# A change to a kernel

A Trainium2 kernel in Tile for eight cores. Each change is traced through the code before it is run; then its result is given, and at the end why.

## The inputs

From the reference program:

~~~python
D_MODEL = 1024
BATCH = 1
SEQ = 256
DEPTH = 2
D_FF = 2816
CHUNK = 128
A_GROUPS = 4
A_GROUP_CH = 128
A_HALF = A_GROUPS * A_GROUP_CH
N_HEADS = 8
HEAD_DIM = 64
ATT_W = N_HEADS * HEAD_DIM
IDX_HEADS = 8
IDX_DIM = 64
TOPK_MAX = 256
Q_BLOCK = 128
ROPE_THETA = 10000.0
EPS = 1e-6
SPLIT_SIZES = (A_HALF, A_HALF, ATT_W, ATT_W, ATT_W, IDX_HEADS * IDX_DIM, IDX_DIM, IDX_HEADS, D_MODEL, D_MODEL)
SPLIT_POINTS = tuple(int(v) for v in np.cumsum(SPLIT_SIZES)[:-1])
N_IN = int(sum(SPLIT_SIZES))
kernel_name = "hybrid_gmlp_dsa_macaron"
_drawn_inputs = setup_float32
def setup_float32(seed: int = 0) -> dict:
    key = jax.random.key(0)
    ks = jax.random.split(key, 20)
    f32 = jnp.float32
    def nrm(k, shape, scale):
        return jax.random.normal(k, shape, f32) * scale
    def gain(k, shape):
        return 1.0 + 0.05 * jax.random.normal(k, shape, f32)
    return {
        "x": jax.random.normal(ks[0], (BATCH, SEQ, D_MODEL), f32),
        "ffn1_norm": gain(ks[1], (DEPTH, D_MODEL)),
        "ffn1_w_gu": nrm(ks[2], (DEPTH, D_MODEL, 2 * D_FF), D_MODEL ** -0.5),
        "ffn1_w_down": nrm(ks[3], (DEPTH, D_FF, D_MODEL), D_FF ** -0.5),
        "mix_norm": gain(ks[4], (DEPTH, D_MODEL)),
        "w_in": nrm(ks[5], (DEPTH, D_MODEL, N_IN), D_MODEL ** -0.5),
        "b_gate": nrm(ks[6], (DEPTH, 2 * D_MODEL), 0.02),
        "gmlp_ln_g": gain(ks[7], (DEPTH, A_HALF)),
        "gmlp_ln_b": nrm(ks[8], (DEPTH, A_HALF), 0.02),
        "gmlp_w_s": nrm(ks[9], (DEPTH, A_GROUPS, CHUNK, CHUNK), 0.5 * CHUNK ** -0.5),
        "gmlp_b_s": 1.0 + 0.1 * jax.random.normal(ks[10], (DEPTH, A_GROUPS, CHUNK), f32),
        "w_pa": nrm(ks[11], (DEPTH, A_HALF, D_MODEL), A_HALF ** -0.5),
        "w_pb": nrm(ks[12], (DEPTH, ATT_W, D_MODEL), ATT_W ** -0.5),
        "w_out": nrm(ks[13], (DEPTH, D_MODEL, D_MODEL), D_MODEL ** -0.5),
        "ffn2_norm": gain(ks[14], (DEPTH, D_MODEL)),
        "ffn2_w_gu": nrm(ks[15], (DEPTH, D_MODEL, 2 * D_FF), D_MODEL ** -0.5),
        "ffn2_w_down": nrm(ks[16], (DEPTH, D_FF, D_MODEL), D_FF ** -0.5),
        "final_norm": gain(ks[17], (D_MODEL,)),
    }
def setup_float32(seed=0):
    import zlib
    import numpy as np
    out = dict(_drawn_inputs(seed))
    spreads = {}
    factors = {'b_gate': 8.0, 'gmlp_ln_g': 5.261, 'gmlp_ln_b': 8.0}
    for name, (base, spread) in spreads.items():
        noise = np.random.default_rng([zlib.crc32(name.encode()), seed]).standard_normal(out[name].shape)
        drawn = base * np.exp(spread * noise) if base else spread * noise
        out[name] = __import__('jax').numpy.asarray(drawn.astype(out[name].dtype))
    for name, factor in factors.items():
        out[name] = (out[name] * factor).astype(out[name].dtype)
    return out
def setup_inputs():
    return {k: jnp.asarray(v).astype(jnp.bfloat16) for k, v in setup_float32(0).items()}
~~~

## The kernel

This version passes the check below. Parts that the changes do not touch are left out, as marked.

~~~python
from contextlib import ExitStack
import numpy as np
import ml_dtypes
from concourse import bass, mybir
BF = mybir.dt.bfloat16
F32 = mybir.dt.float32
AF = mybir.ActivationFunctionType
OP = mybir.AluOpType
AX = mybir.AxisListType
ALL = [list(range(8))]
C8 = ("core_a", "core_b", "hbm")
C4 = ("core_a", "core_b")
D, T, L, FF = 1024, 256, 2, 2816
FS = FF // 8
NEG = -1.0e30
SENT = -3.0e38
EPS = 1e-6
ATT = 64 ** -0.5
MT = [(0, 128), (128, 128), (256, 96)]
GC = 0.7978845608028654
GK = 0.044715
def input_shard_spec():
    return {
        "mix_norm": (None, C8),
# ... lines 25 to 36 left out
def _tables():
    bf = ml_dtypes.bfloat16
    p = np.arange(128)
    t = np.arange(T, dtype=np.float64)
    inv = 10000.0 ** (-(2.0 * (p % 32)) / 64.0)
    ang = inv[:, None] * t[None, :]
    cos = np.cos(ang)
    sin = np.sin(ang) * np.where((p % 64) < 32, -1.0, 1.0)[:, None]
    ident = np.eye(128)
    sel = np.zeros((128, 2, 8))
    for g in range(2):
        sel[p, g, g * 4 + p // 32] = 1.0
    cf = np.concatenate([cos, sin], axis=1).astype(np.float32)
    perm = np.zeros((128, 128))
    swap = (p // 64) * 64 + ((p % 64) + 32) % 64
    perm[swap, p] = 1.0
    delta = (p[:, None] % 32 == np.arange(32)[None, :]).astype(np.float64)
    tril = np.tril(np.ones((128, 128)))
    rep = np.zeros((128, 128))
    rep[p % 32, p] = 1.0
    ones = np.tile(np.array([[1.0 / D, 4.0 / D]]), (128, 1))
    cb = np.concatenate([ident, perm, delta, ones, tril, -rep, sel.reshape(128, 16)], axis=1).astype(bf)
    s = np.arange(T)
    cz = np.zeros((8, 32, T), bf)
    for r in range(8):
        tok = np.concatenate([c * 128 + r * 16 + np.arange(16) for c in range(2)])
        cz[r] = np.where(s[None, :] <= tok[:, None], 0.0, NEG).astype(bf)
    return cf, cb, cz
def kernel(tc, ins, outs):
    nc = tc.nc
    PE, DVE, ACT, POOL, SP = nc.tensor, nc.vector, nc.scalar, nc.gpsimd, nc.sync
    cf_np, cb_np, cz_np = _tables()
    cf_d = nc.inline_tensor(cf_np, name="cf_tab")
    cb_d = nc.inline_tensor(cb_np, name="cb_tab")
    cz_d = nc.inline_tensor(cz_np, name="cz_tab")
    out = outs[0]
# ... lines 73 to 75 left out
    ET = mybir.EngineType
    with ExitStack() as es:
        P = es.enter_context(tc.sbuf_pool(name="persist", bufs=1))
        WP = es.enter_context(tc.sbuf_pool(name="wts", bufs=2))
        W2 = es.enter_context(tc.sbuf_pool(name="work", bufs=2))
        PS = es.enter_context(tc.psum_pool(name="ps", bufs=2))
        es.enter_context(tc.manual_schedule(engines={ET.PE, ET.DVE, ET.Activation, ET.Pool, ET.SP}))
        def dep(inst, on):
            tc.add_manual_dep(inst.ins, on.ins.name, mybir.DependencyInfo(
                mybir.DependencyClass.Sync, mybir.DependencyReason.DATA), reason="pace")
        queue = []
        key = [None]
        def enq(cost, o, i, **kw):
            queue.append((cost, o, i, kw, key[0]))
        def need(*k):
            while any(q[4] == k for q in queue):
                pump(.01)
        def pump(budget, after=None):
            while queue and budget > 0:
                c, o, i, kw, _ = queue.pop(0)
                q = SP.dma_start(o, i, **kw)
                if after is not None:
                    dep(q, after)
                budget -= c
        wgu, wd, mw = {}, {}, [{} for _ in range(L)]
        def plan_gu(f, l, parts=(0, 1), step=2):
            if (f, l) not in wgu:
                wgu[f, l] = WP.tile([128, 8, 2, FS], BF, name="wgu")
            t = wgu[f, l]
            key[0] = ("gu", f, l)
            src = ins[f"ffn{f}_w_gu"][l].rearrange("(k p) (g c) -> p k g c", p=128, g=2)
            for q in parts:
                for kh in range(0, 8, step):
                    enq(.275 * step, t[:, kh:kh + step, q, :], src[:, kh:kh + step, q, bass.ds(pid_sp * FS, FS)])
        def plan_d(f, l, parts=(0, 1, 2)):
            if (f, l) not in wd:
                wd[f, l] = WP.tile([128, 3, D], BF, name="wd")
            t = wd[f, l]
            key[0] = ("d", f, l)
            src = ins[f"ffn{f}_w_down"][l]
            for j in parts:
                o, m = MT[j]
                enq(0.75, t[0:m, j, :], src[o:o + m, :])
        def w1(l, nm, shape, dt=BF):
            t = WP.tile(shape, dt, name=nm, bufs=1)
            mw[l][nm] = t
            key[0] = (nm, l)
            return t
        def plan_qk1(l):
            wi = ins["w_in"][l].rearrange("(k p) n -> p k n", p=128)
            t = w1(l, "qk1", [128, 8, 128])
            enq(.75, t[:, :, 0:64], wi[:, :, bass.ds(pid_sp * 64 + 2560, 64)])
            enq(.75, t[:, :, 64:128], wi[:, :, 3072:3136])
        def plan_wi(l):
            wi = ins["w_in"][l].rearrange("(k p) n -> p k n", p=128)
            t = w1(l, "wi", [128, 8, 8])
            enq(.45, t[:], wi[:, :, 3136:3144])
        def plan_qk2(l):
            wi = ins["w_in"][l].rearrange("(k p) n -> p k n", p=128)
            t = w1(l, "qk2", [128, 8, 128])
            enq(.75, t[:, :, 0:64], wi[:, :, bass.ds(pid_sp * 64 + 1024, 64)])
            enq(.75, t[:, :, 64:128], wi[:, :, bass.ds(pid_sp * 64 + 1536, 64)])
        def plan_vvu(l):
            wi = ins["w_in"][l].rearrange("(k p) n -> p k n", p=128)
            t = w1(l, "vvu", [128, 8, 192])
            enq(.75, t[:, :, 0:64], wi[:, :, bass.ds(pid_sp * 64 + 512, 64)])
            enq(.75, t[:, :, 64:128], wi[:, :, bass.ds(pid_sp * 64, 64)])
            enq(.75, t[:, :, 128:192], wi[:, :, bass.ds(pid_sp * 64 + 2048, 64)])
        def plan_g(l):
            wi = ins["w_in"][l].rearrange("(k p) n -> p k n", p=128)
            t = w1(l, "g", [128, 8, 2, 128])
            for j in range(2):
                for k in range(0, 8, 4):
                    enq(.75, t[:, k:k + 4, j, :], wi[:, k:k + 4, bass.ds(pid_sp * 128 + 3144 + j * 1024, 128)])
        def plan_small(l, pid=None):
            pid = pid_sp if pid is None else pid
            t = w1(l, "ws", [128, 128])
            enq(.2, t[:], ins["gmlp_w_s"][l, 0])
            t = w1(l, "bs", [128, 1])
            enq(.06, t[:], ins["gmlp_b_s"][l].rearrange("o p -> p o"), allow_slow_non_contiguous=True)
            t = w1(l, "lng", [128, 2, 64])
            enq(.1, t[:, 0, :], ins["gmlp_ln_g"][l:l + 1, :].broadcast_to([128, 64]))
            enq(.1, t[:, 1, :], ins["gmlp_ln_b"][l:l + 1, :].broadcast_to([128, 64]))
            t = w1(l, "bg", [128, 2])
            enq(.06, t[:], ins["b_gate"][l].rearrange("(j c) -> c j", j=2)[bass.ds(pid * 128, 128), :], allow_slow_non_contiguous=True)
        def plan_mix3(l):
            pa = w1(l, "pa", [64, 8, 128])
            enq(.75, pa[:], ins["w_pa"][l].rearrange("(r p) n -> p r n", p=64))
            pb = w1(l, "pb", [64, 8, 128])
            enq(.75, pb[:], ins["w_pb"][l].rearrange("(r p) n -> p r n", p=64))
            wo = w1(l, "wo", [128, 8, 128])
            wos = ins["w_out"][l].rearrange("(r p) n -> p r n", p=128)
            for k in range(0, 8, 4):
                enq(.75, wo[:, k:k + 4], wos[:, k:k + 4])
        xin = P.tile([128, 2, D], BF, name="xin")
        cb = P.tile([128, cb_np.shape[1]], BF, name="cb")
        identb, permb = cb[:, 0:128], cb[:, 128:256]
        delta32, onesb, trilb, nrepb = cb[:, 256:288], cb[:, 288:290], cb[:, 290:418], cb[:, 418:546]
        sel = cb[:, 546:562].rearrange("p (g h) -> p g h", g=2)
        g0 = P.tile([8, 128], BF, name="g0")
        SP.dma_start(xin[:, 0, :], ins["x"][0, 0:128, :])
        ACT.dma_start(cb[:, 0:128], cb_d[:, 0:128])
        ACT.dma_start(xin[:, 1, :], ins["x"][0, 128:256, :])
        ACT.dma_start(g0[:], ins["ffn1_norm"][0].rearrange("(k p) -> k p", p=128))
        plan_gu(1, 0)
        pump(99)
        ACT.dma_start(cb[:, 128:562], cb_d[:, 128:562])
        plan_d(1, 0)
        pump(99)
        xown = P.tile([128, 2, 128], BF, name="xown")
        SP.dma_start(xown[:], ins["x"][0].rearrange("(c p) f -> p c f", p=128)[:, :, bass.ds(pid_sp * 128, 128)])
        gains = P.tile([128, 7], BF, name="gains")
        cf = P.tile([128, cf_np.shape[1]], F32, name="cf")
        cosT, sinT = cf[:, 0:256], cf[:, 256:512]
        identf = P.tile([128, 128], F32, name="identf")
        czb = P.tile([32, T], BF, name="czb")
# ... lines 192 to 194 left out
        enq(.8, cf[:], cf_d[:, :])
        enq(.1, czb[:], cz_d[bass.ds(pid_sp, 1), :, :].rearrange("o p s -> (o p) s"))
        plan_qk2(0)
        pump(99)
        plan_vvu(0)
        warm_t = P.tile([128, 512], BF, name="warm")
        POOL.memset(warm_t[:], 0.0)
        warm_p = PS.tile([128, 512], F32, name="w", bufs=1)
        mhalf = P.tile([128, 2], F32, name="mhalf")
        qscale = P.tile([128, 1], F32, name="qscale")
        DVE.memset(qscale[0:64], -ATT)
        DVE.memset(qscale[64:128], 1.0)
        early_t = P.tile([1, 16], BF, name="early")
        DVE.tensor_copy(early_t[:], warm_t[0:1, bass.ds(pid_v * 16, 16)])
        DVE.memset(mhalf[:], -0.5)
        hids = [P.tile([128, 384], BF, name=f"hid{h}") for h in range(2)]
        for t in hids:
            POOL.memset(t[:, FS:384], 0.0)
        gainf = P.tile([128, 7], F32, name="gainf")
        gainh = P.tile([128, 7], F32, name="gainh")
        xT = P.tile([128, 2, 128], F32, name="xT")
        xTg = P.tile([128, 2, 128], F32, name="xTg")
        xgt = [P.tile([128, 8, 128], BF, name=f"xg{i}") for i in range(4)]
        NX = 6 * L
        ssg = [P.tile([128, 8, 1], F32, name=f"ssg{i}") for i in range(NX)]
        rst = [P.tile([128, 8, 128], BF, name=f"rs{i}") for i in range(4)]
        qx = P.tile([128, 8, 2, 16], BF, name="qx")
        qxa = P.tile([128, 8, 2, 16], BF, name="qxa")
        kag = P.tile([128, 8, T], BF, name="kag")
        vag = P.tile([128, 8, 128], BF, name="vag")
        lst = P.tile([128, 8, 4], F32, name="lst")
        uag = P.tile([64, 8, T], BF, name="uag")
        oag = [P.tile([64, 8, 4, 32], BF, name=f"oag{g}") for g in range(2)]
        zag = [P.tile([128, 8, 128], BF, name=f"zag{h}") for h in range(2)]
# ... lines 229 to 232 left out
        sems = list(cc.sems)
        def bcast(dst, src, dst_tile, repeat=None, rearrange=None, sizes=None):
            s = sems.pop(0)
            inc = cc.remote_dma_broadcast_einops(dst, src, remote_sem=s, repeat=repeat, rearrange=rearrange, sizes=sizes)
            cc.wait_inc(s, inc, acquire=[dst_tile[:]])
        act = ACT.activation
        cnt = [0]
        def warm(n, cols=512, after=None):
            for _ in range(n):
                i = PE.matmul(warm_p[:, 0:cols], warm_t[:, 0:128], warm_t[:, 0:cols], start=True, stop=True)
                if after is not None:
                    dep(i, after)
        def publish(h, ps, half, gi, final=False, hook=lambda: None):
            o = Src()
# ... lines 247 to 252 left out
            xb = W2.tile([128, 128], BF, name="xb", bufs=3)
            o.xb = DVE.scalar_tensor_tensor(xb[:], ps[:], gs[:, gi:gi + 1], xTg[:, h, :], OP.mult, OP.add)
            if final:
                pt = PS.tile([128, 128], BF, name="c")
                PE.transpose(pt[:], xb[:], identb)
                hook()
            else:
                bcast(o.x[:], xb[:], o.x, repeat="R p f -> S p R f")
            DVE.scalar_tensor_tensor(xT[:, h, :], ps[:], coef, xT[:, h, :], OP.mult, OP.add)
            o.sq = W2.tile([128, 128], BF, name="sq")
            act(o.sq[:], xT[:, h, :], AF.Square)
            if final:
                xb = W2.tile([128, 128], BF, name="xbT", bufs=2)
# ... lines 266 to 268 left out
        def publish2(o, tag="c"):
            p1 = PS.tile([128, 1], F32, name=tag, bufs=1 if tag == "b" else 2)
            PE.matmul(p1[:], o.sq[:], onesb[:, o.x4:o.x4 + 1], start=True, stop=True)
            ss = W2.tile([128, 1], F32, name="ss", bufs=3)
            DVE.tensor_scalar(ss[:], p1[:], (4.0 if o.x4 else 1.0) * EPS / 8, None, OP.add)
            n = o.n
            bcast(ssg[n][:], ss[:], ssg[n], repeat="R p f -> S p R f")
            def ssq():
                v = W2.tile([128, 1], F32, name="v", bufs=3)
                DVE.tensor_reduce(v[:], ssg[n][:, :, 0], AX.X, OP.add)
                return v
            o.ssq = ssq
        def regain(gnext):
            act(xTg[:], xT[:], AF.Copy, scale=gainf[:, gnext:gnext + 1])
        class Src:
            pass
        def rstd(o):
            v = o.ssq()
            r = W2.tile([128, 1], F32, name="r", bufs=4)
            POOL.tensor_tensor(r[:], v[:], mhalf[:, 0:1], OP.pow)
            return r
        def rbc(r, dst):
            ps = PS.tile([128, 128], F32, name="c")
            PE.matmul(ps[:], r[:].broadcast_to([128, 128]), identf, start=True, stop=True)
            act(dst, ps[:], AF.Copy)
        def ffn(f, l, S, gi, ri, final=False, pump0=0, pump1=(0, 0, 0), first=None, post=lambda: None, post2=None, pools=None):
            wg, w_d = wgu[f, l], wd[f, l]
            need("gu", f, l)
            st8 = [Src(), Src()]
            def dgr(h):
                o = st8[h]
                o.dg = W2.tile([128, 128], BF, name="dgr")
                DVE.tensor_scalar(o.dg[:], identb, o.r[:], o.r[:], OP.mult, OP.mult)
            def gmm(h):
                o = st8[h]
                o.pg = PS.tile([128, FS], F32, name="a")
                for k in range(8):
                    i = PE.matmul(o.pg[:], S[h].x[:, k, :], wg[:, k, 0, :], start=k == 0, stop=k == 7)
                    if k == 0:
                        first = i
                return first
            def umm(h, tag="b", mid=None):
                o = st8[h]
                o.pu = PS.tile([128, FS], F32, name=tag, bufs=1 if tag == "b" else 2)
                for k in range(8):
                    if mid and k == 4:
                        mid()
                    i = PE.matmul(o.pu[:], S[h].x[:, k, :], wg[:, k, 1, :], start=k == 0, stop=k == 7)
                return i
            def gate(h):
                o = st8[h]
                th = W2.tile([128, FS], BF, name="th")
                act(th[:], o.pg[:], AF.Tanh, scale=o.r[:])
                o.a = W2.tile([128, FS], F32, name="a")
                DVE.scalar_tensor_tensor(o.a[:], th[:], 1.0, o.pg[:], OP.add, OP.mult)
            def hid(h):
                o = st8[h]
                DVE.tensor_tensor(hids[h][:, 0:FS], o.pu[:], o.a[:], OP.mult)
            def tr(h, eng):
                o = st8[h]
                pt = PS.tile([128, 3, 128], F32, name="c")
                for j in range(3):
                    PE.matmul(pt[:, j, :], hids[h][:, j * 128:j * 128 + 128], o.dg[:], start=True, stop=True)
                o.hT = W2.tile([128, 3, 128], BF, name="hT")
                if eng is ACT:
                    act(o.hT[:], pt[:], AF.Copy)
                else:
                    DVE.tensor_copy(o.hT[:], pt[:])
            def down(h, q):
                o = st8[h]
                if q == 0:
                    o.st = W2.tile([128, 8, 128], BF, name="st")
                for fts, tag in (((0, 1, 2, 3), "d"),) if q == 0 else (((4, 5), "d"), ((6, 7), "c")):
                    pd = PS.tile([128, len(fts), 128], F32, name=tag)
# ... lines 343 to 345 left out
                    if tag == "c" or q == 0:
                        act(o.st[:, fts[0]:fts[-1] + 1, :], pd[:], AF.Copy)
                    else:
                        DVE.tensor_copy(o.st[:, fts[0]:fts[-1] + 1, :], pd[:])
# ... lines 350 to 353 left out
            def summ(h, hook=lambda: None):
                rr = rst[(ri * 2 + h) % 4]
                ps = PS.tile([128, 128], F32, name="c")
                for k in range(8):
                    i = PE.matmul(ps[:], identb, rr[:, k, :], start=k == 0, stop=k == 7)
                o = publish(h, ps, False, gi, final, hook)
                o.last = i
                return o
            st8[0].r = rstd(S[0])
            i = gmm(0)
            if not first:
                publish2(S[1])
            pump(min(pump0, 2), i)
            if first:
                st8[1].r = rstd(S[1])
# ... lines 369 to 403 left out
            post()
            if not post2:
                warm(2)
            o0 = summ(0)
            pump(pump1[2], o0.last)
            if not final:
                warm(3)
            o1 = summ(1, (lambda: publish2(o0, "b")) if final else (lambda: None))
            if not final:
                publish2(o0)
            if post2:
                post2()
                warm(2)
            return [o0, o1]
        def swap_w(l):
            m = mw[l]
            m["qk1s"] = WP.tile([128, 8, 128], BF, name="qk1s", bufs=1)
            sw = m["qk1s"][:].rearrange("p k (b h c) -> p (k b) h c", b=2, h=2)
            so = m["qk1"][:].rearrange("p k (b h c) -> p (k b) h c", b=2, h=2)
            for q in range(2):
                DVE.tensor_copy(sw[:, :, q, :], so[:, :, 1 - q, :])
        def setup(l):
            m = mw[l]
            for nm in ("ws", "bs", "lng", "bg"):
                need(nm, l)
            wm = W2.tile([128, 128], BF, name="wm")
            m["wm"] = wm
            rs = W2.tile([128, 1], F32, name="rs")
            DVE.scalar_tensor_tensor(wm[:], m["ws"][:], 1.0, trilb, OP.mult, OP.mult, accum_out=rs[:])
            m["bgf"] = WP.tile([128, 2], F32, name="bgf", bufs=1)
            DVE.tensor_scalar(m["bgf"][:], m["bg"][:], 0.5, None, OP.mult)
            DVE.tensor_scalar(rs[:], rs[:], 0.5, None, OP.mult)
            bsf = W2.tile([128, 1], F32, name="bsf")
            DVE.tensor_scalar(bsf[:], m["bs"][:], 0.5, None, OP.mult)
            m["gf"] = WP.tile([128, 64], F32, name="gf", bufs=1)
            DVE.tensor_scalar(m["gf"][:], m["lng"][:, 0, :], 0.5, None, OP.mult)
            m["bt"] = WP.tile([128, 64], F32, name="bt", bufs=1)
            DVE.tensor_scalar(m["bt"][:], m["lng"][:, 1, :], rs[:], bsf[:], OP.mult, OP.add)
        def setup2(l):
            m = mw[l]
            pw = PS.tile([128, 128], BF, name="c")
            PE.transpose(pw[:], m["wm"][:], identb)
            m["wsT"] = WP.tile([128, 128], BF, name="wsT", bufs=1)
            act(m["wsT"][:], pw[:], AF.Copy)
        def mixer(l, S, gi, pumps):
            m = mw[l]
            R1 = W2.tile([128, 2, 128], BF, name="R1", bufs=1)
            QK = W2.tile([128, 2, 128], BF, name="QK", bufs=1)
            rb = W2.tile([128, 2, 128], F32, name="rb", bufs=1)
            hown = W2.tile([128, 8, 4, 2, 16], BF, name="hown", bufs=1)
            vt = W2.tile([128, 2, 64], BF, name="vt", bufs=1)
            ls = W2.tile([128, 2, 2], F32, name="ls", bufs=1)
            gx, gx2, yy = (W2.tile([128, 2, 128], F32, name=n_, bufs=1) for n_ in ("gx", "gx2", "yy"))
            G1, B1 = (W2.tile([128, 2, 64], F32, name=n_, bufs=1) for n_ in ("G1", "B1"))
            r = [None] * 2
            def mm8(w, h, tag="a"):
                pa = PS.tile([128, 128], F32, name=tag, bufs=1 if tag == "b" else 2)
                ii = []
                for k in range(8):
                    ii.append(PE.matmul(pa[:], w[:, k, :], S[h].x[:, k, :], start=k == 0, stop=k == 7))
                return pa, ii
            def cs(tab, h):
                return tab[:, h * 128:h * 128 + 128]
            def rope_mul(pa, tab, h, nm, scale=None):
                t = W2.tile([128, 128], F32, name=nm)
                if scale is not None:
                    DVE.scalar_tensor_tensor(t[:], pa[:], scale[:], cs(tab, h), OP.mult, OP.mult)
                else:
                    DVE.tensor_tensor(t[:], pa[:], cs(tab, h), OP.mult)
                return t
            def perm(xs):
                pb = PS.tile([128, 128], F32, name="b", bufs=1)
                PE.matmul(pb[:], permb, xs[:], start=True, stop=True)
                return pb
            def own(h):
                DVE.tensor_copy(hown[:, :, :, h, :], S[h].x[:, :, bass.ds(pid_v * 16, 16)].unsqueeze(2).broadcast_to([128, 8, 4, 16]))
# ... lines 480 to 483 left out
            pump(pumps[0], ii[0])
            publish2(S[1])
            pb0, _ = mm8(m["qk1s"], 0, "b")
            t1 = rope_mul(pa0, cosT, 0, "t1")
            t2 = rope_mul(pb0, sinT, 0, "t2")
            r[0] = rstd(S[0])
            DVE.tensor_tensor(R1[:, 0, :], t1[:], t2[:], OP.add)
            own(0)
            pa1, _ = mm8(m["qk1"], 1)
            pb1, _ = mm8(m["qk1s"], 1, "b")
            t1 = rope_mul(pa1, cosT, 1, "t1")
            own(1)
            r[1] = rstd(S[1])
            t2 = rope_mul(pb1, sinT, 1, "t2")
            i = DVE.tensor_tensor(R1[:, 1, :], t1[:], t2[:], OP.add)
            bcast(qx[64:128], R1[0:64].rearrange("p c (s q) -> p c s q", s=8), qx, rearrange="R p c S q -> S p R c q")
            pump(pumps[1], i)
            need("vvu", l)
            rbc(r[0], rb[:, 0, :])
            pwi = PS.tile([128, 8], F32, name="c")
            for k in range(8):
                PE.matmul(pwi[:], hown[:, k].rearrange("p g c q -> p (g c q)"), m["wi"][:, k, :], start=k == 0, stop=k == 7)
            Wg = W2.tile([128, 2, 32], BF, name="Wg", bufs=1)
            wcol = W2.tile([128, 2], F32, name="wcol", bufs=1)
            for g in range(2):
                jk = W2.tile([128, 8], F32, name="jk")
                DVE.scalar_tensor_tensor(jk[:], pwi[:], 1.0, sel[:, g, :], OP.mult, OP.mult, accum_out=wcol[:, g:g + 1])
            for g in range(2):
                DVE.tensor_scalar(Wg[:, g, :], delta32, wcol[:, g:g + 1], None, OP.mult)
            xs, ta, tb = [], [], []
            pq = []
            for h in range(2):
                pa, _ = mm8(m["qk2"], h, "d")
                x_ = W2.tile([128, 128], BF, name="xs")
                act(x_[:], pa[:], AF.Copy, scale=qscale[:])
                xs.append(x_)
                pq.append(pa)
            pbA = perm(xs[0])
            ta.append(rope_mul(pq[0], cosT, 0, "ta", qscale))
            kif = R1[64:128].rearrange("p c t -> p (c t)")
            qf = qx[64:128].rearrange("p r c q -> p (r c q)")
            def vvu(h, ks, pv=None):
                if pv is None:
                    pv = PS.tile([128, 192], F32, name="d")
                for k in ks:
                    PE.matmul(pv[:], S[h].x[:, k, :], m["vvu"][:, k, :], start=k == 0, stop=k == 7)
                return pv
            rl = W2.tile([128, 2, T], BF, name="rl", bufs=1)
            psc = []
            for g in range(2):
                p_ = PS.tile([128, T], F32, name="a")
                PE.matmul(p_[:], qf[:, g * 128:g * 128 + 128], kif, start=True, stop=True)
                psc.append(p_)
            pss = PS.tile([32, T], F32, name="c")
            PE.matmul(pss[:], identb[0:32, 0:32], czb[:], start=True, stop=False)
            act(rl[:, 0, :], psc[0][:], AF.Relu)
            rbc(r[1], rb[:, 1, :])
            DVE.tensor_scalar(rl[:, 1, :], psc[1][:], 0.0, None, OP.max)
            for g in range(2):
                PE.matmul(pss[:], Wg[:, g, :], rl[:, g, :], start=False, stop=g == 1)
            tb.append(rope_mul(pbA, sinT, 0, "tb"))
            ta.append(rope_mul(pq[1], cosT, 1, "ta", qscale))
            pbB = perm(xs[1])
            pv0 = vvu(0, range(3))
            work = W2.tile([32, T], F32, name="wk", bufs=1)
            DVE.tensor_tensor(work[:], pss[:], rb[0:32].rearrange("p c t -> p (c t)"), OP.mult)
            tb.append(rope_mul(pbB, sinT, 1, "tb"))
            for h in range(2):
                pv = pv0 if h == 0 else vvu(1, range(8))
                if h == 0:
                    vvu(0, range(3, 8), pv0)
                act(gx[:, h, :], pv[:, 0:128], AF.Copy, scale=r[h][:])
                act(gx2[:, h, :], pv[:, 0:128], AF.Square, scale=r[h][:])
                if h == 0:
                    pvs = pv
            for h, pv_ in ((0, pvs), (1, pv)):
                act(vt[:, h, :], pv_[:, 128:192], AF.Copy, scale=r[h][:])
            for h in range(2):
                POOL.tensor_tensor(ta[h][:], ta[h][:], tb[h][:], OP.add)
                POOL.tensor_tensor(QK[:, h, :], ta[h][:], rb[:, h, :], OP.mult)
            bcast(qxa[64:128], QK[0:64].rearrange("p c (s q) -> p c s q", s=8), qxa, rearrange="R p c S q -> S p R c q")
            bcast(kag[64:128], QK[64:128].rearrange("p c t -> p (c t)"), kag, repeat="R p f -> S p R f")
            bcast(vag[:], vt[:].rearrange("p c d -> p (c d)"), vag, repeat="R p f -> S p R f")
            tg = []
            def gates(j):
                need("g", l)
                p_ = PS.tile([128, 2, 128], F32, name="a")
                for h in range(2):
                    for k in range(8):
                        PE.matmul(p_[:, h, :], m["g"][:, k, j, :], S[h].x[:, k, :], start=k == 0, stop=k == 7)
                gs = W2.tile([128, 2, 128], F32, name="gs")
                act(gs[:], p_[:], AF.Copy)
                th = W2.tile([128, 2, 128], F32, name=f"tg{j}", bufs=1)
                tg.append((gs, th))
            def gate_mul(j):
                POOL.tensor_tensor(tg[j][0][:], tg[j][0][:], rb[:], OP.mult)
            def gate_tanh(j):
                act(tg[j][1][:], tg[j][0][:], AF.Tanh, scale=0.5, bias=m["bgf"][:, j:j + 1])
            def gelu1():
                DVE.scalar_tensor_tensor(gx2[:], gx2[:], 1.0 / GK, gx[:], OP.add, OP.mult)
                act(gx2[:], gx2[:], AF.Tanh, scale=GC * GK)
            def gelu2():
                jk = W2.tile([128, 64], F32, name="jk2")
                for h in range(2):
                    DVE.scalar_tensor_tensor(yy[:, h, 0:64], gx2[:, h, 0:64], 1.0, gx[:, h, 0:64], OP.add, OP.mult, accum_out=ls[:, h, 0:1])
                    act(jk[:], yy[:, h, 0:64], AF.Square, scale=512 ** -0.5, accum_out=ls[:, h, 1:2])
            def stat_send():
                bcast(lst[:], ls[:].rearrange("p h c -> p (h c)"), lst, repeat="R p f -> S p R f")
            def gelu3():
                DVE.scalar_tensor_tensor(yy[:, :, 64:128], gx2[:, :, 64:128], 1.0, gx[:, :, 64:128], OP.add, OP.mult)
            def ub_pre():
                POOL.tensor_tensor(G1[:], yy[:, :, 64:128], m["gf"][:].unsqueeze(1).broadcast_to([128, 2, 64]), OP.mult)
                POOL.tensor_tensor(B1[:], yy[:, :, 64:128], m["bt"][:].unsqueeze(1).broadcast_to([128, 2, 64]), OP.mult)
            st4 = W2.tile([128, 4], F32, name="st4")
            st42 = st4[:].rearrange("p (h c) -> p h c", h=2)
            m2 = W2.tile([128, 2], F32, name="m2")
            nmu = W2.tile([128, 2], F32, name="nmu")
            lr = W2.tile([128, 2], F32, name="lr")
            nb = W2.tile([128, 2], F32, name="nb")
            uT = W2.tile([64, 2, 128], BF, name="uT", bufs=1)
            vf = W2.tile([128, 2, 64], BF, name="vf", bufs=1)
            def ln1():
                DVE.tensor_reduce(st4[:], lst[:].rearrange("p r c -> p c r"), AX.X, OP.add)
            def ln2():
                DVE.scalar_tensor_tensor(m2[:], st42[:, :, 0], -1.0 / 512 ** 2, st42[:, :, 0], OP.mult, OP.mult)
            def ln3():
                DVE.tensor_tensor(m2[:], st42[:, :, 1], m2[:], OP.add)
                DVE.tensor_scalar(nmu[:], st42[:, :, 0], -1.0 / 512, None, OP.mult)
            def ln4():
                DVE.tensor_scalar(m2[:], m2[:], 0.0, 4 * EPS, OP.max, OP.add)
                POOL.tensor_tensor(lr[:], m2[:], mhalf[:], OP.pow)
                POOL.tensor_tensor(nb[:], nmu[:], lr[:], OP.mult)
            def vf_(h):
                DVE.tensor_scalar(vf[:, h, :], yy[:, h, 0:64], lr[:, h:h + 1], nb[:, h:h + 1], OP.mult, OP.add)
                pm = PS.tile([128, 64], F32, name="a")
                PE.matmul(pm[:], m["wsT"][:], vf[:, h, :], start=True, stop=True)
                ubs.append(pm)
            ubs = []
            def uag_send():
                bcast(uag[:], uT[:].rearrange("p h t -> p (h t)"), uag, repeat="R p f -> S p R f")
            def causal():
                for g in range(2):
                    PE.matmul(psA[g][:], nrepb[0:32], czb[:], start=False, stop=False, skip_group_check=True)
            psA = [None, None]
            def heads(g):
                psA[g] = PS.tile([128, T], F32, name="d")
                for j in range(4):
                    h8 = g * 4 + j
                    PE.matmul(psA[g][j * 32:j * 32 + 32, :], qxa[64:128, h8].rearrange("p c q -> p (c q)"), kag[64:128, h8, :],
                              start=True, stop=False, skip_group_check=True)
            gates(0)
            setup2(l)
            fill = {
                2: [gelu1, lambda: gate_mul(0)],
                4: [gelu2, stat_send, lambda: gates(1)],
                5: [gelu3, ub_pre, lambda: gate_mul(1), lambda: gate_tanh(0)],
                6: [lambda: heads(0), lambda: heads(1), causal, lambda: warm(2), lambda: gate_tanh(1), lambda: regain(gi)],
                8: [ln1],
                9: [ln2],
                10: [ln3],
                11: [ln4],
                14: [lambda: vf_(0), lambda: vf_(1)],
            }
            step = 0
            warm(2)
            for it in range(8):
                m8 = W2.tile([32, 8], F32, name="m8")
                i = DVE.max(m8[:], work[:])
                pump(pumps[2][it], i)
                for f_ in fill.get(step, ()):
                    f_()
                step += 1
                i = DVE.match_replace(work[:], m8[:], work[:], SENT)
                if 3 <= it <= 6:
                    warm(3, after=i)
                for f_ in fill.get(step, ()):
                    f_()
                step += 1
            mkb = W2.tile([32, T], BF, name="mkb", bufs=1)
            DVE.tensor_scalar(mkb[:], work[:], -2.0e38, NEG, OP.is_gt, OP.mult)
            for g in range(2):
                PE.matmul(psA[g][:], nrepb[0:32], mkb[:], start=False, stop=True, skip_group_check=True)
            prs = []
            pus = []
            for g in range(2):
                uf = W2.tile([128, 64], F32, name="uf")
                DVE.tensor_tensor(uf[:], ubs[g][:], G1[:, g, :], OP.mult)
                ubs[g] = uf
            for g in range(2):
                ub = W2.tile([128, 64], BF, name="ub")
                DVE.tensor_tensor(ub[:], ubs[g][:], B1[:, g, :], OP.add)
                pu = PS.tile([64, 128], BF, name="c")
                PE.transpose(pu[:], ub[:], identb)
                pus.append(pu)
            act(uT[:, 0, :], pus[0][:], AF.Copy)
            warm(3)
            for g in range(2):
                mn = W2.tile([128, 1], F32, name="mn")
                DVE.tensor_reduce(mn[:], psA[g][:], AX.X, OP.min)
                pr = W2.tile([128, T], BF, name="pr")
                sme = W2.tile([128, 1], F32, name="sme")
                act(pr[:], psA[g][:], AF.Exp, scale=-1.0, bias=mn[:], accum_out=sme[:])
                prs.append((pr, sme))
            DVE.tensor_copy(uT[:, 1, :], pus[1][:])
            uag_send()
            def norm(g):
                rc = W2.tile([128, 1], F32, name="rc")
                DVE.reciprocal(rc[:], prs[g][1][:])
                dg = W2.tile([128, 128], BF, name="dg")
                yield
                DVE.tensor_scalar(dg[:], identb, rc[:], None, OP.mult)
                pt = PS.tile([128, 2, 128], F32, name="a")
                for j in range(2):
                    PE.matmul(pt[:, j, :], prs[g][0][:, j * 128:j * 128 + 128], dg[:], start=True, stop=True)
                pT = W2.tile([128, 2, 128], BF, name="pT")
                pTs.append(pT)
                if g == 0:
                    act(pT[:], pt[:], AF.Copy)
                    yield
                else:
# ... lines 704 to 709 left out
            next(n0)
            warm(1)
            next(n1)
            next(n1)
            next(n1)
            for g in range(2):
                po = PS.tile([64, 4, 32], F32, name="d")
# ... lines 717 to 719 left out
                ob = W2.tile([64, 4, 32], BF, name="ob")
                if g == 0:
                    act(ob[:], po[:], AF.Copy)
                else:
                    i = DVE.tensor_copy(ob[:], po[:])
# ... lines 725 to 729 left out
            for h in range(2):
                py = PS.tile([128, 128], F32, name="c")
                for k in range(8):
                    PE.matmul(py[:], m["pa"][:, k, :], uag[:, k, h * 128:h * 128 + 128], start=k == 0, stop=k == 7)
                za = W2.tile([128, 128], F32, name="za")
                DVE.scalar_tensor_tensor(za[:], tg[0][1][:, h, :], 1.0, py[:], OP.add, OP.mult)
                zas.append(za)
            pys = [PS.tile([128, 8, 16], F32, name="a") for h in range(2)]
            for ks in (range(4), range(4, 8)):
# ... lines 739 to 741 left out
                if ks[0] == 0:
                    warm(1)
            for h in range(2):
                py = pys[h]
                zb = W2.tile([128, 128], F32, name="zb")
                DVE.scalar_tensor_tensor(zb[:], tg[1][1][:, h, :], 1.0, py[:].rearrange("p r q -> p (r q)"), OP.add, OP.mult)
                z = W2.tile([128, 128], BF, name="z")
                DVE.tensor_tensor(z[:], zb[:], zas[h][:], OP.add)
                bcast(zag[h][:], z[:], zag[h], repeat="R p f -> S p R f")
            warm(4)
            res = []
            for h in range(2):
                po = PS.tile([128, 128], F32, name="a")
                for k in range(8):
                    PE.matmul(po[:], m["wo"][:, k, :], zag[h][:, k, :], start=k == 0, stop=k == 7)
                res.append(publish(h, po, True, gi))
            publish2(res[0])
            warm(2)
            return res
        warm(6)
        pgm = PS.tile([128, 8], BF, name="c")
        PE.transpose(pgm[:], g0[:], identb[0:8, 0:8])
        g0f = P.tile([128, 8], F32, name="g0f")
        DVE.tensor_copy(g0f[:], pgm[:])
        S0 = []
        for h in range(2):
# ... lines 768 to 770 left out
            ss0 = P.tile([128, 1], F32, name=f"ss0_{h}")
            S0.append((o, xt, ss0))
        def load_x(h):
            o, xt, ss0 = S0[h]
            jk = W2.tile([128, D], BF, name="jkx", bufs=1)
            act(jk[:], xin[:, h, :], AF.Square, scale=2.0 * D ** -0.5, accum_out=ss0[:])
            for q in range(2):
                pt = PS.tile([128, 4, 128], BF, name="da"[h])
                for j in range(4):
                    k = q * 4 + j
                    PE.transpose(pt[:, j, :], xin[:, h, k * 128:k * 128 + 128], identb)
                if (h, q) == (0, 1):
                    for j in range(4):
# ... lines 784 to 791 left out
        def pool_small(l):
            keep = list(queue)
            queue.clear()
            plan_small(l, pid_p)
            while queue:
                c, o, i, kw, _ = queue.pop(0)
                POOL.dma_start(o, i, **kw)
            queue.extend(keep)
        def pool_loads():
            for j, nm in ((2, "mix_norm"), (4, "ffn2_norm")):
                POOL.dma_start(gains[:, j:j + 2], ins[nm].rearrange("l p -> p l"), allow_slow_non_contiguous=True)
            POOL.dma_start(gains[:, 1:2], ins["ffn1_norm"][1:2, bass.ds(pid_p * 128, 128)].rearrange("l p -> p l"), allow_slow_non_contiguous=True)
            POOL.dma_start(gains[:, 6:7], ins["final_norm"].rearrange("(p o) -> p o", o=1), allow_slow_non_contiguous=True)
            pool_small(0)
        def own_x():
            for h in range(2):
                pt = PS.tile([128, 128], BF, name="a")
                PE.transpose(pt[:], xown[:, h, :], identb)
                act(xT[:, h, :], pt[:], AF.Copy)
        def own_gain():
            DVE.tensor_copy(gainf[:, 1:7], gains[:, 1:7])
            DVE.tensor_scalar(gainh[:, 1:7], gainf[:, 1:7], 0.5, None, OP.mult)
            regain(2)
        S = [s[0] for s in S0]
        plan_g(0)
        for l in range(L):
            last = l == L - 1
            g2 = 6 if last else 1
            S = ffn(1, l, S, 2 + l, 2 * l, pump0=(0, 6.2)[l], pump1=((0, 0, .7), (0, 0, 0))[l], post=lambda: (own_gain() if l == 0 else None, swap_w(l)), post2=lambda: setup(l),
# ... lines 821 to 827 left out
            S = mixer(l, S, 4 + l, ((1.4, 2.9, (.5, 0, .5, 0, .5, 1, 1, 1), 1.2), (1.4, 1.5, (.5, 0, .5, 0, .5, 1, 1, 1), 1.2))[l])
# ... lines 829 to 836 left out
            S = ffn(2, l, S, g2, 2 * l + 1, final=last, pump0=6, pump1=(0, 0, .7) if l == 0 else (0, 0, 0), pools=(lambda: pool_small(l + 1)) if l == 0 else None)
        publish2(S[1])
        r0 = rstd(S[0])
        ot = [W2.tile([128, D], BF, name="ot", bufs=2) for _ in range(2)]
        xo = [S[h].x[:].rearrange("p r f -> p (r f)") for h in range(2)]
        def fin(h, r_):
            DVE.tensor_scalar(ot[h][:, 0:640], xo[h][:, 0:640], r_[:], None, OP.mult)
            act(ot[h][:, 640:], xo[h][:, 640:], AF.Copy, scale=r_[:])
            rows = slice(h * 128, h * 128 + 128)
            SP.dma_start(out[0, rows, 0:640], ot[h][:, 0:640])
            ACT.dma_start(out[0, rows, 640:], ot[h][:, 640:])
# ... lines 848 to 850 left out
~~~

## The check

Each version is built for the chip and then run in the instruction-level simulator with its race detector on. The run must end, and the outputs must be finite and agree with the reference within bounds. A version can fail by a data race, a semaphore race, a deadlock, NaN or inf, wrong values, a read of memory that it has not written, or a refusal by the build. The simulator fills memory that was never written with NaN and refuses most reads of bytes that still belong to an earlier tile. Tile gives a tile its slot at its first write; tiles of one tag take their slots in the order in which the code first writes them, while other ready work may be reordered; a deadlock over slots is found when the kernel is built.

## Change 1, to the kernel above

~~~diff
--- before.py
+++ after.py
@@ -15,6 +15,7 @@
 NEG = -1.0e30
 SENT = -3.0e38
 EPS = 1e-6
+TINY = 2.0 ** -100
 ATT = 64 ** -0.5
 MT = [(0, 128), (128, 128), (256, 96)]
 GC = 0.7978845608028654
@@ -53,14 +54,15 @@
     delta = (p[:, None] % 32 == np.arange(32)[None, :]).astype(np.float64)
     tril = np.tril(np.ones((128, 128)))
     rep = np.zeros((128, 128))
-    rep[p % 32, p] = 1.0
+    for q in (0, 32):
+        rep[p % 32 + q, p] = 1.0
     ones = np.tile(np.array([[1.0 / D, 4.0 / D]]), (128, 1))
     cb = np.concatenate([ident, perm, delta, ones, tril, -rep, sel.reshape(128, 16)], axis=1).astype(bf)
     s = np.arange(T)
     cz = np.zeros((8, 32, T), bf)
     for r in range(8):
         tok = np.concatenate([c * 128 + r * 16 + np.arange(16) for c in range(2)])
-        cz[r] = np.where(s[None, :] <= tok[:, None], 0.0, NEG).astype(bf)
+        cz[r] = np.where(s[None, :] <= tok[:, None], (s[None, :] + 1) * -TINY, NEG).astype(bf)
     return cf, cb, cz
 def kernel(tc, ins, outs):
     nc = tc.nc
@@ -412,7 +414,6 @@
             if not final:
                 publish2(o0)
             if post2:
-                post2()
                 warm(2)
             return [o0, o1]
         def swap_w(l):
@@ -448,6 +449,8 @@
         def mixer(l, S, gi, pumps):
             m = mw[l]
             R1 = W2.tile([128, 2, 128], BF, name="R1", bufs=1)
+            KF = W2.tile([128, 2, 128], F32, name="KF", bufs=1)
+            KN = W2.tile([128, 2, 128], BF, name="KN", bufs=1)
             QK = W2.tile([128, 2, 128], BF, name="QK", bufs=1)
             rb = W2.tile([128, 2, 128], F32, name="rb", bufs=1)
             hown = W2.tile([128, 8, 4, 2, 16], BF, name="hown", bufs=1)
@@ -487,7 +490,8 @@
             t1 = rope_mul(pa0, cosT, 0, "t1")
             t2 = rope_mul(pb0, sinT, 0, "t2")
             r[0] = rstd(S[0])
-            DVE.tensor_tensor(R1[:, 0, :], t1[:], t2[:], OP.add)
+            DVE.tensor_tensor(R1[0:64, 0, :], t1[0:64], t2[0:64], OP.add)
+            DVE.tensor_tensor(KF[64:128, 0, :], t1[64:128], t2[64:128], OP.add)
             own(0)
             pa1, _ = mm8(m["qk1"], 1)
             pb1, _ = mm8(m["qk1s"], 1, "b")
@@ -495,7 +499,8 @@
             own(1)
             r[1] = rstd(S[1])
             t2 = rope_mul(pb1, sinT, 1, "t2")
-            i = DVE.tensor_tensor(R1[:, 1, :], t1[:], t2[:], OP.add)
+            i = DVE.tensor_tensor(R1[0:64, 1, :], t1[0:64], t2[0:64], OP.add)
+            DVE.tensor_tensor(KF[64:128, 1, :], t1[64:128], t2[64:128], OP.add)
             bcast(qx[64:128], R1[0:64].rearrange("p c (s q) -> p c s q", s=8), qx, rearrange="R p c S q -> S p R c q")
             pump(pumps[1], i)
             need("vvu", l)
@@ -508,8 +513,9 @@
             for g in range(2):
                 jk = W2.tile([128, 8], F32, name="jk")
                 DVE.scalar_tensor_tensor(jk[:], pwi[:], 1.0, sel[:, g, :], OP.mult, OP.mult, accum_out=wcol[:, g:g + 1])
+            DVE.tensor_tensor(KN[64:128, 0, :], KF[64:128, 0, :], rb[64:128, 0, :], OP.mult)
             for g in range(2):
-                DVE.tensor_scalar(Wg[:, g, :], delta32, wcol[:, g:g + 1], None, OP.mult)
+                act(Wg[:, g, :], delta32, AF.Copy, scale=wcol[:, g:g + 1])
             xs, ta, tb = [], [], []
             pq = []
             for h in range(2):
@@ -518,9 +524,12 @@
                 act(x_[:], pa[:], AF.Copy, scale=qscale[:])
                 xs.append(x_)
                 pq.append(pa)
+                if h == 0:
+                    rbc(r[1], rb[:, 1, :])
+                    DVE.tensor_tensor(KN[64:128, 1, :], KF[64:128, 1, :], rb[64:128, 1, :], OP.mult)
             pbA = perm(xs[0])
             ta.append(rope_mul(pq[0], cosT, 0, "ta", qscale))
-            kif = R1[64:128].rearrange("p c t -> p (c t)")
+            kif = KN[64:128].rearrange("p c t -> p (c t)")
             qf = qx[64:128].rearrange("p r c q -> p (r c q)")
             def vvu(h, ks, pv=None):
                 if pv is None:
@@ -534,19 +543,25 @@
                 p_ = PS.tile([128, T], F32, name="a")
                 PE.matmul(p_[:], qf[:, g * 128:g * 128 + 128], kif, start=True, stop=True)
                 psc.append(p_)
-            pss = PS.tile([32, T], F32, name="c")
-            PE.matmul(pss[:], identb[0:32, 0:32], czb[:], start=True, stop=False)
+            pss = PS.tile([64, 128], F32, name="c")
+            for h in range(2):
+                PE.matmul(pss[h * 32:h * 32 + 32, :], identb[0:32, 0:32], czb[:, h * 128:h * 128 + 128], start=True, stop=False, skip_group_check=True)
             act(rl[:, 0, :], psc[0][:], AF.Relu)
-            rbc(r[1], rb[:, 1, :])
             DVE.tensor_scalar(rl[:, 1, :], psc[1][:], 0.0, None, OP.max)
             for g in range(2):
-                PE.matmul(pss[:], Wg[:, g, :], rl[:, g, :], start=False, stop=g == 1)
+                for h in range(2):
+                    PE.matmul(pss[h * 32:h * 32 + 32, :], Wg[:, g, :], rl[:, g, h * 128:h * 128 + 128], start=False, stop=g == 1, skip_group_check=True)
             tb.append(rope_mul(pbA, sinT, 0, "tb"))
             ta.append(rope_mul(pq[1], cosT, 1, "ta", qscale))
             pbB = perm(xs[1])
             pv0 = vvu(0, range(3))
-            work = W2.tile([32, T], F32, name="wk", bufs=1)
-            DVE.tensor_tensor(work[:], pss[:], rb[0:32].rearrange("p c t -> p (c t)"), OP.mult)
+            score = W2.tile([64, 128], F32, name="score", bufs=1)
+            work = W2.tile([64, 128], F32, name="wk", bufs=1)
+            SL = W2.tile([64, 64], F32, name="SL", bufs=1)
+            SW = W2.tile([64, 64], F32, name="SW", bufs=1)
+            SX = W2.tile([64, 64], F32, name="SX", bufs=1)
+            th_ = W2.tile([64, 1], F32, name="th_", bufs=1)
+            DVE.tensor_copy(score[:], pss[:])
             tb.append(rope_mul(pbB, sinT, 1, "tb"))
             for h in range(2):
                 pv = pv0 if h == 0 else vvu(1, range(8))
@@ -632,6 +647,7 @@
                     PE.matmul(psA[g][j * 32:j * 32 + 32, :], qxa[64:128, h8].rearrange("p c q -> p (c q)"), kag[64:128, h8, :],
                               start=True, stop=False, skip_group_check=True)
             gates(0)
+            setup(l)
             setup2(l)
             fill = {
                 2: [gelu1, lambda: gate_mul(0)],
@@ -646,23 +662,37 @@
             }
             step = 0
             warm(2)
+            def exch(c0, c1, fn):
+                for h in range(2):
+                    fn(SW[h * 32:h * 32 + 32, c0:c1], SL[32 - h * 32:64 - h * 32, c0:c1])
+            def act_copy(o, i):
+                act(o, i, AF.Copy)
+            src = score
             for it in range(8):
-                m8 = W2.tile([32, 8], F32, name="m8")
-                i = DVE.max(m8[:], work[:])
+                m8 = SL[:, it * 8:it * 8 + 8]
+                i = DVE.max(m8, src[:])
                 pump(pumps[2][it], i)
                 for f_ in fill.get(step, ()):
                     f_()
                 step += 1
-                i = DVE.match_replace(work[:], m8[:], work[:], SENT)
-                if 3 <= it <= 6:
-                    warm(3, after=i)
+                if it < 7:
+                    i = DVE.match_replace(work[:], m8, src[:], SENT)
+                    src = work
+                    if 3 <= it <= 6:
+                        warm(3, after=i)
+                if it in (3, 6):
+                    exch((0, 32)[it // 6], (32, 56)[it // 6], act_copy)
                 for f_ in fill.get(step, ()):
                     f_()
                 step += 1
-            mkb = W2.tile([32, T], BF, name="mkb", bufs=1)
-            DVE.tensor_scalar(mkb[:], work[:], -2.0e38, NEG, OP.is_gt, OP.mult)
+            exch(56, 64, DVE.tensor_copy)
+            DVE.tensor_tensor(SX[:], SL[:], SW[:, ::-1], OP.max)
+            DVE.tensor_reduce(th_[:], SX[:], AX.X, OP.min)
+            mkb = W2.tile([64, 128], BF, name="mkb", bufs=1)
+            DVE.tensor_scalar(mkb[:], score[:], th_[:], NEG, OP.is_lt, OP.mult)
             for g in range(2):
-                PE.matmul(psA[g][:], nrepb[0:32], mkb[:], start=False, stop=True, skip_group_check=True)
+                for h in range(2):
+                    PE.matmul(psA[g][:, h * 128:h * 128 + 128], nrepb[h * 32:h * 32 + 32], mkb[h * 32:h * 32 + 32, :], start=False, stop=h == 1, skip_group_check=True)
             prs = []
             pus = []
             for g in range(2):
~~~

### Trace

1. Hunks in order.
 - `TINY = 2.0 ** -100` is a new constant.
 - `rep` gains a second block of 32 rows, so `nrepb` rows 32 to 63 are now non-zero.
 - `cz` holds `-(s+1)*TINY` where it held 0.
 - `post2()` is no longer called in `ffn`.
 - New W2 tiles: `KF` (F32), `KN` (BF).
 - The second half of the rope sum goes to `KF[64:128]` instead of `R1[64:128]`.
 - `KN[64:128]` is made from `KF` and `rb`; `Wg` moves to ACT; `rbc(r[1])` moves earlier; `kif` reads `KN`.
 - `pss` becomes [64, 128], tag "c", with eight-way split matmuls becoming two halves.
 - `score`, `SL`, `SW`, `SX`, `th_` appear, and `work` becomes [64, 128].
 - `setup(l)` is called in `mixer` before `setup2(l)`.
 - The top-64 loop writes `SL`, exchanges halves into `SW`, and merges.
 - `mkb` is [64, 128]; four matmuls add it to `psA`.

2. Constants. `(s+1)*2**-100` for s+1 from 1 to 256 needs at most 8 significant bits, so bf16 holds it exactly. `causal()` also reads `czb`; through `-rep` it adds at most 2^-92 to allowed logits, which is nothing. For row 32+j, `rep[p % 32 + 32, p] = 1.0` gives ones where p % 32 == j, the same pattern as row j. `causal` still uses `nrepb[0:32]` only. Values are right.

3. Does dropping `post2()` leave a reader without data? `setup` writes `m["wm"]`, `bgf`, `gf`, `bt`. The first reader in order is `setup2(l)` (`wm`), now directly after `setup(l)`; `gate_tanh(0)` and `ub_pre` come in fill step 5. `ws`, `bs`, `lng` and `bg` were loaded before the old, earlier call. The `if post2:` branch still runs `warm(2)`. On DVE, `setup` follows the rope and score work, none of which waits for `setup2`. No cycle arises.

4. Are `KF` and `KN` written before they are read? `KF[64:128, 0]` and `KF[64:128, 1]` are written by the split adds; only partitions 64:128 are read. `KN[64:128, 0, :]` needs `rb[:, 0]`, from `rbc(r[0], ...)` issued before `pwi`. `KN[64:128, 1, :]` follows `rbc(r[1], ...)` in the same `if h == 0`. `kif` takes partitions 64:128 only, and the `qx` broadcast reads `R1[0:64]`, still written. All operands start at 64, one quadrant.

5. Does the moved `rbc` upset tag "c" (two slots)? Writes run: rbc r0, `pwi`, rbc r1, `pss`. The third waits for the ACT copy of the first; `pss` waits for the DVE readers of `pwi`, the `jk` lines, which precede the second `KN` on DVE. On ACT the order is both `Wg`, `xs[0]`, rbc copy, `xs[1]`; each waits only on earlier PE or DVE work. No slot cycle.

6. `pss`. The first matmuls have K=32 from partition 0 and write partitions 0:32, then 32:64: one row tile, two column tiles, which the PSUM page permits in one bank. `start=True` clears each written quadrant separately, so the second start does not undo the first. The `Wg` matmuls have K=128 and M=32, again into partitions 0:32 and 32:64. `score` copies all 64 partitions. The former product with `rb` is replaced by scaling the keys before the relu; the key factor is positive, so ranking by key is preserved.

7. The loop by hand. At it=0, `DVE.max` writes `SL[:, 0:8]` from `score`, then `match_replace` writes all of `work`. At it=3, `SL[:, 0:32]` is full, and `exch` takes (0,32)[0]=0 to (32,56)[0]=32. At it=6, columns 32 to 56 are full and `exch` takes 32 to 56. At it=7, `SL[:, 56:64]` is written with no replace. `exch(56, 64, DVE.tensor_copy)` completes `SW`. Every byte of `SW` is written before `SX`. For h=0 the copy is `SW[0:32]` from `SL[32:64]`, for h=1 `SW[32:64]` from `SL[0:32]`.

8. Is the threshold the 64th largest of 256? Both lists are descending, and max(A[i], B[63-i]) over i is the top 64 of their union, so the minimum is the 64th value. Both row groups get the same value. Zero ties are separated by `TINY`, lower key first. A row with fewer than 64 allowed keys gets `th_` = NEG; `is_lt` then masks nothing, and `causal()` already masks the rest. Finite and correct.

9. `SW[:, ::-1]` is a step of -1 as a DVE input. The VectorE page allows step ±1 in its fast mode, so hardware accepts it; whether the slice syntax builds is not shown by the printed code.

10. The mask matmuls are `PE.matmul(psA[g][:, h * 128:h * 128 + 128], nrepb[h * 32:h * 32 + 32], mkb[h * 32:h * 32 + 32, :], ...)`. For h=0 operands start at partition 0, K=32: row tile 0. For h=1 they start at 32, K=32: row tile 32. Both write all 128 partitions of `psA[g]`, which is [128, 256] F32, 1 KiB, one bank, at columns 0:128 and 128:256. They are adjacent on PE with nothing between.

11. Does anything separate them? Both are PE instructions, so only queue order holds. The Trainium skill's TensorE page says that matmuls in different row groups run concurrently, starting about 4 ns apart. The PSUM page says that two TensorE writes from different row tiles of one tiling mode into one bank and quadrant raise a collision at four or more columns. Here there are 128 columns in all four quadrants. Disjoint columns are no defence, since each bank is one RAM per partition.

12. Did the earlier code already do this? `heads` uses K=64 from partition 64 with 32 output partitions, then `causal` K=32 with 128 outputs: different tiling modes. The old mask matmul used `nrepb[0:32]` once per bank. So the pair in step 10 is new in kind: one 32-row, 128-column mode, row tiles 0 and 32, one bank, for g=0 and again for g=1.

13. Remaining matters. `th_` is [64,1] F32 with `score` on the same partitions; `mkb` is bf16 and NEG fits. New SBUF is some 2.5 KiB a partition; the total cannot be formed from the printed lines. Parts of `norm`, `publish` and `ffn` are left out and do not bear on this.

14. Weighing. Data flow, initialisation, slots and the selection arithmetic hold. One fault stands: the paired row tiles in one PSUM bank, met in the first layer's mixer on every schedule, since the two are neighbours. The forecast is a PSUM bank conflict, a race under B. The doubt is whether the simulator models concurrency between row tiles; if it does not, the values come out right and the version passes.

Verdict before the run: it fails with a data race (chance of passing: 46 in 100).

### Result

The version failed with a data race.

~~~text
concourse.bass_interp.WorkerRaceCondition: Worker process crashed during simulation: 1 (exit code 1), 2 (exit code 1), 3 (exit code 1), 4 (exit code 1), 5 (exit code 1), 6 (exit code 1), 7 (exit code 1), 8 (exit code 1)
Worker 1 raised bass_rust.PsumBankConflict: PSUM bank conflict (core 0): PE WRITE(d_745) and the earlier PE WRITE(d_745) both use PSUM bank 4, partitions 0-31, and nothing orders them: the earlier instruction is PE instruction #558 and engine PE is only synchronized with PE instructions through #504. PSUM collision: two Tensor Engine matmuls from different row tiles (stationary operands at SBUF partitions 0 and 32, tiling mode 32x128) write the same PSUM bank quadrant (partitions 0-127 and 0-127) without ordering. The PE array runs different row tiles of one tiling mode concurrently; on trn2 t [cut]
Prior Instruction I-811 :  PE Matmult wait:S[DVE_88]>=88 out=[dt.float32@d_745_set:[[256, 128], [1, 128]]] in=[dt.bfloat16@mkb_809_set:[[128, 32], [1, 128]], dt.bfloat16@cb_115_set+418:[[562, 32], [1, 128]]] start_tensor_calc=False stop_tensor_calc=False tile_size=(32, 128) tile_position=(0, 0) ldweights=False  layer=timed_kernel
Current Instruction I-812 :  PE Matmult out=[dt.float32@d_745_set+128:[[256, 128], [1, 128]]] in=[dt.bfloat16@mkb_809_set+4096:[[128, 32], [1, 128]], dt.bfloat16@cb_115_set+18402:[[562, 32], [1, 128]]] start_tensor_calc=False stop_tensor_calc=True tile_size=(32, 128) tile_position=(32, 0) ldweights=False  update:S[PE_88]+=2 layer=timed_kernel
Prior Instruction Traceback:
File "kernel.py", line 858, in kernel
S = mixer(l, S, 4 + l, ((1.4, 2.9, (.5, 0, .5, 0, .5, 1, 1, 1), 1.2), (1.4, 1.5, (.5, 0, .5, 0, .5, 1, 1, 1), 1.2))[l])
File "kernel.py", line 695, in mixer
PE.matmul(psA[g][:, h * 128:h * 128 + 128], nrepb[h * 32:h * 32 + 32], mkb[h * 32:h * 32 + 32, :], start=False, stop=h == 1, skip_group_check=True)
~~~

## Trying a fix

Steps 10 and 11 found it: I-811 and I-812 are `h` 0 and 1, row tiles 0 and 32 in mode 32x128, both writing `d_745`, bank 4. The message is cut after "on trn2 t". One row tile must feed each bank, so `mkb` returns to partitions 0:32.

~~~diff
--- before.py
+++ after.py
@@ -689,9 +689,9 @@
             DVE.tensor_tensor(SX[:], SL[:], SW[:, ::-1], OP.max)
             DVE.tensor_reduce(th_[:], SX[:], AX.X, OP.min)
-            mkb = W2.tile([64, 128], BF, name="mkb", bufs=1)
-            DVE.tensor_scalar(mkb[:], score[:], th_[:], NEG, OP.is_lt, OP.mult)
+            mkb = W2.tile([32, T], BF, name="mkb", bufs=1)
+            for h in range(2):
+                DVE.tensor_scalar(mkb[:, h * 128:h * 128 + 128], score[h * 32:h * 32 + 32], th_[h * 32:h * 32 + 32], NEG, OP.is_lt, OP.mult)
             for g in range(2):
-                for h in range(2):
-                    PE.matmul(psA[g][:, h * 128:h * 128 + 128], nrepb[h * 32:h * 32 + 32], mkb[h * 32:h * 32 + 32, :], start=False, stop=h == 1, skip_group_check=True)
+                PE.matmul(psA[g][:], nrepb[0:32], mkb[:], start=False, stop=True, skip_group_check=True)
             prs = []
             pus = []
~~~

Each `psA[g]` now gets one mask matmul from row tile 0, so no pair of row tiles remains. The second `tensor_scalar` reads partitions 32:64 and writes 0:32, a crossing `exch` already makes on DVE. `mkb` grows from 256 to 512 bytes a partition, against an unknown total. Values past the conflict, chiefly the selection with bf16 keys, have not been compared yet. These risks are smaller than the gain. Chance of passing: 86 in 100.

The patched version passed the check.

The run confirms the cure in build and simulator; the patched version was not run on a chip. It adds no order beyond the data's own. It gives up the one 64-partition mask write for two 32-partition ones, and rows 32 to 63 of `nrepb` are now unread. "One row tile must feed each bank" is too wide: `heads` writes `psA[g]` from partition 64 in another tiling mode, and that passes. For the same reason "no pair of row tiles remains" holds only for row tiles of one tiling mode.

## Why change 1 failed

The deciding rule is on the PSUM page of the Trainium skill: different row tiles of one tiling mode may not write one bank and quadrant at once, and software must keep them apart. Before the change, the single mask matmul per `psA[g]` read `nrepb[0:32]`, the row tile that `causal` uses, so queue order sufficed. A chip would be harmed: the page measured error 1004 at four or more fp32 columns.

The trace in hindsight. The cause was the right one, and steps 10 and 11 decided it.

Step 1 is false in "eight-way split matmuls becoming two halves": the old `pss` took one `czb` matmul and one per g, each over all 256 columns; the new code splits each of those in two.

The doubt in step 14, whether the simulator models row-tile concurrency, is settled as far as the verdict goes: its race detector reports the pair, because nothing orders the two matmuls. The patched version keeps the `SW[:, ::-1]` line, so step 9's build doubt is settled as well, for the build and simulator only.

Step 13 formed no space total; the patched version takes 256 bytes a partition more for `mkb` and fits. Its figure of some 2.5 KiB is off: `KF`, `KN`, `score`, `SL`, `SW`, `SX` and `th_` come to 2,820 bytes a partition, about 2.75 KiB, and in the failing version to about 1.9 KiB net of the smaller `work` and `mkb` and the dropped `m8` tiles.

To carry over. When a matmul is split into pieces whose operands start in different row tiles, here by output columns, check whether pieces of one tiling mode write the same PSUM bank and quadrants with nothing but queue order between them; separate columns are not enough.
